# A change to a kernel

A Trainium2 kernel in raw Bass. Each change is traced through the code before it is run; then its result is given, and at the end why.

## The inputs

From the reference program:

~~~python
D_MODEL = 1024
BATCH = 1
SEQ = 256
DEPTH = 2
CONV_CH = D_MODEL // 2
CONV_WIDTH = 31
NSA_HEADS = 8
NSA_KV_HEADS = 2
HEAD_DIM = (D_MODEL // 2) // NSA_HEADS
CMP_BLOCK = 32
CMP_STRIDE = 16
CMP_HIDDEN = 256
SEL_BLOCK = 64
SEL_TOP_N = 16
WINDOW = 512
Q_BLOCK = 128
FORCE_SCORE = 1e4
SHORT_CONV_WIDTH = 3
MEM_LEN = 256
XA_HEADS = 4
XA_HEAD_DIM = D_MODEL // XA_HEADS
N_GROUPS = 4
EXPERTS_PER_GROUP = 8
N_EXPERTS = N_GROUPS * EXPERTS_PER_GROUP
EXPERT_HIDDEN = D_MODEL // 2
EXPERT_TOP_K = 2
DISPATCH_ROWS = 256
DN_ALPHA = (2 * DEPTH) ** 0.25
DN_BETA = (8 * DEPTH) ** -0.25
LN_EPS = 1e-5
NEG_INF = -1e30
KV_COLS = NSA_KV_HEADS * HEAD_DIM
EVEN_SPLIT_SIZES = (CONV_CH, CONV_CH, NSA_HEADS * HEAD_DIM, KV_COLS, KV_COLS, KV_COLS, KV_COLS, KV_COLS, KV_COLS, 3 * NSA_HEADS)
EVEN_IN_COLS = sum(EVEN_SPLIT_SIZES)
kernel_name = 'hybrid_conformer_nsa_shortconv_hmoe'
~~~

The reference program's inputs, by name, type and shape:

~~~text
x: float32 [1, 256, 1024]
mem: float32 [1, 256, 1024]
mem_wk: float32 [1024, 1024]
mem_wv: float32 [1024, 1024]
ev_w_in: float32 [1, 1024, 2328]
ev_conv_w: float32 [1, 31, 512]
ev_conv_b: float32 [1, 512]
ev_cnorm_g: float32 [1, 512]
ev_cnorm_b: float32 [1, 512]
ev_cmp_pe_k: float32 [1, 32, 64]
ev_cmp_w1_k: float32 [1, 2048, 256]
ev_cmp_w2_k: float32 [1, 256, 64]
ev_cmp_pe_v: float32 [1, 32, 64]
ev_cmp_w1_v: float32 [1, 2048, 256]
ev_cmp_w2_v: float32 [1, 256, 64]
ev_w_out: float32 [1, 1024, 1024]
od_w_in: float32 [1, 1024, 3072]
od_conv_w: float32 [1, 3, 1024]
od_w_out: float32 [1, 1024, 1024]
ln_mix_g: float32 [2, 1024]
ln_mix_b: float32 [2, 1024]
xa_wq: float32 [2, 1024, 1024]
xa_wo: float32 [2, 1024, 1024]
ln_xa_g: float32 [2, 1024]
ln_xa_b: float32 [2, 1024]
moe_wg: float32 [2, 1024, 4]
moe_bg: float32 [2, 4]
moe_we: float32 [2, 1024, 4, 8]
moe_be: float32 [2, 4, 8]
moe_w1: float32 [2, 32, 1024, 512]
moe_w3: float32 [2, 32, 1024, 512]
moe_w2: float32 [2, 32, 512, 1024]
ln_ffn_g: float32 [2, 1024]
ln_ffn_b: float32 [2, 1024]
~~~

## The kernel

This version passes the check below. Parts that the changes do not touch are left out, as marked.

~~~python
import math
from contextlib import ExitStack
import concourse.bass as bass
from concourse import mybir
F32 = mybir.dt.float32
BF16 = mybir.dt.bfloat16
U32 = mybir.dt.uint32
I32 = mybir.dt.int32
ACT = mybir.ActivationFunctionType
ALU = mybir.AluOpType
AX = mybir.AxisListType.X
P = 128
D = 1024
S = 256
TT = S // P
KC = D // P
DEPTH = 2
CONV_CH = D // 2
CC = CONV_CH // P
TAPS = 31
PAD = TAPS - 1
HEADS = 8
HD = (D // 2) // HEADS
CMP_STRIDE = 16
NCMP = (S - 32) // CMP_STRIDE + 1
XH = 4
NG = 4
EPG = 8
NE = NG * EPG
# ... lines 30 to 44 left out
class Steps:
    def __init__(self, eng, sem):
        self.eng, self.sem, self.n = eng, sem, 0
    def mark(self, ins):
        ins.then_inc(self.sem, 1)
        self.n += 1
        return self.n
    def wait(self, n=None):
        self.eng.wait_ge(self.sem, self.n if n is None else n)
    def do(self, ins):
        self.mark(ins)
        self.wait()
def program(nc, T, out):
    ctx = ExitStack()
    with ctx:
        def sb(name, shape, dt=F32):
            return ctx.enter_context(nc.sbuf_tensor(name, shape, dt))
        def sem(name):
            return ctx.enter_context(nc.semaphore(name))
# ... lines 64 to 74 left out
            return found
        qT, aT, kT, blocks = views("slot6", (CC, S), (CC, PAD + S), (2, 2 * S), (2, 16, 2, 16))
        prob, probT = views("slot7", (2, 2, 2 * S), (2, 2, TT, S))
        x = sb("x", [P, TT, D])
        xT = sb("xT", [P, KC, S])
        memT, oT = views("slot8", (KC, S), (KC, S))
        qxT = memT
        mem_kT = sb("mem_kT", [P, KC, S])
# ... lines 83 to 88 stand in the diff
        pcT = sb("pcT", [16, 2, S])
        k_cmpT = sb("k_cmpT", [P, 2, 16])
        v_cmp = sb("v_cmp", [16, 2, HD])
        ghidT = sb("ghidT", [P, 2, 64])
        w2c = sb("w2c", [P, 2, 2, HD])
        gates = sb("gates", [P, TT, 24])
        stat = sb("stat", [P, 64])
        scr = sb("scr", [P, 2, S])
        ident = sb("ident", [P, P])
# ... lines 98 to 102 left out
        causal16 = sb("causal16", [P, P], BF16)
        ident16 = sb("ident16", [P, P], BF16)
# ... lines 105 to 113 left out
        cw = sb("cw", [P, TAPS * CC])
# ... lines 115 to 159 left out
        banks = [ctx.enter_context(nc.psum_tensor(f"bank{i}", [P, 512], F32)) for i in range(8)]
# ... lines 161 to 183 left out
        convt_ready = sem("convt_ready")
        a_out = sem("a_out")
        z_ready = sem("z_ready")
        blocks_ready = sem("blocks_ready")
        gelu_tanh = sem("gelu_tanh")
        gelu_out = sem("gelu_out")
        neg_max = sem("neg_max")
        prob_ready = sem("prob_ready")
# ... lines 192 to 197 stand in the diff
        n_ready = sem("n_ready")
        row_scale = [sem(f"row_scale{t}") for t in range(TT)]
        bank_stats = sem("bank_stats")
        act_plain = [sem(f"act_plain{t}") for t in range(TT)]
        dve_plain = sem("dve_plain")
        out_ready = sem("out_ready")
        x_ready = [sem(f"x_ready{t}") for t in range(TT)]
        xT_half = sem("xT_half")
# ... lines 206 to 234 left out
        bank_of, fills, rotation = {}, [0] * 8, [0]
# ... lines 236 to 243 left out
        def claim(pe, key, bank=None):
            b = rotation[0] if bank is None else bank
            if bank is None:
                rotation[0] = (b + 1) % 8
            if fills[b]:
                pe.wait_ge(bank_drained[b], fills[b])
            fills[b] += 1
            bank_of[key] = (b, fills[b])
            return banks[b]
        def filled(ins, key):
            ins.then_inc(bank_filled[bank_of[key][0]], 1)
        def wait_filled(eng, key):
            b, n = bank_of[key]
            eng.wait_ge(bank_filled[b], n)
            return banks[b]
        def drained(ins, key):
            ins.then_inc(bank_drained[bank_of[key][0]], 1)
        def wait_drained(eng, key):
            b, n = bank_of[key]
            eng.wait_ge(bank_drained[b], n)
# ... lines 264 to 270 left out
        def _(sp):
# ... lines 272 to 302 left out
            sp.dma_start(gb[:, :, :], T["mem"][0].rearrange("(t p) d -> p t d", p=P)).then_inc(mem_loaded, 16)
            load_cols("q", T["ev_w_in"][0], 1024)
            sp.dma_start(rows1[0:TAPS * CC, :], T["ev_conv_w"][0].rearrange("j (c p) -> (j c) p", p=P)).then_inc(rows_loaded, 16)
            for c, n in ((C_CB, "ev_conv_b"), (C_CG, "ev_cnorm_g"), (C_CN, "ev_cnorm_b")):
                sp.dma_start(rows2[c:c + CC, :], T[n][0].rearrange("(c p) -> c p", p=P)).then_inc(rows_loaded, 16)
# ... lines 308 to 376 left out
        def _(pe):
            mm = nc.tensor.matmul
# ... lines 379 to 469 left out
            for j in range(2):
                ps = claim(pe, ("q", j))
                for c in range(2):
                    ins = by_weight(None, "q", (2 * j + c) * P, xT, ps[:, c * S:(c + 1) * S], 512)
                filled(ins, ("q", j))
# ... lines 475 to 479 left out
            ps = claim(pe, ("z",))
            for b in range(2):
                for k in range(KC):
                    ins = mm(ps[:, b * S:(b + 1) * S], wkv[:, k, b * P:(b + 1) * P], xT[:, k, :], start=(k == 0), stop=(k == KC - 1))
            filled(ins, ("z",))
            ps = claim(pe, ("k",))
            for b, (w, c0) in enumerate(((wkv, 2 * P), (wkw, 0))):
                for k in range(KC):
                    ins = mm(ps[:, b * S:(b + 1) * S], w[:, k, c0:c0 + P], xT[:, k, :], start=(k == 0), stop=(k == KC - 1))
            filled(ins, ("k",))
            for t in range(TT):
                ps = claim(pe, ("v", t))
                for k in range(KC):
                    mm(ps[:, 0:P], xT[:, k, t * P:(t + 1) * P], wkv[:, k, 3 * P:4 * P], start=(k == 0), stop=(k == KC - 1))
                for k in range(KC):
                    ins = mm(ps[:, P:P + 152], xT[:, k, t * P:(t + 1) * P], wkw[:, k, P:280], start=(k == 0), stop=(k == KC - 1))
                filled(ins, ("v", t))
            signal_release("kv", ("v", TT - 1))
            release(pe.nop(), "kw")
            wait_xT(("mem",))
            for j in range(4):
# ... lines 501 to 503 left out
                ps = claim(pe, ("mk", j))
                for c in range(2):
                    ins = by_weight(None, wkey, ((2 * j + c) % 4) * P, memT, ps[:, c * S:(c + 1) * S], 512)
                filled(ins, ("mk", j))
                if j % 2:
                    signal_release(wkey, ("mk", j))
                if j == 2:
                    pe.wait_ge(consts_ready, 2)
                    ps = claim(pe, ("cmean",))
                    for c in range(CC):
                        pe.wait_ge(conv_ready, c + 1)
                        ins = mm(ps[:, 0:S], onesc[:, :], oT[:, c, :], start=(c == 0), stop=(c == CC - 1))
                    filled(ins, ("cmean",))
            ps = claim(pe, ("cvar",))
            for c in range(CC):
                pe.wait_ge(sq_ready, c + 1)
                ins = mm(ps[:, 0:S], onesc[:, :], aT[:, c, PAD:PAD + S], start=(c == 0), stop=(c == CC - 1))
            filled(ins, ("cvar",))
            pe.wait_ge(blocks_ready, 4)
            ps = claim(pe, ("ch",))
            for b in range(2):
                wait_loaded(pe, f"c{b}")
            for j in range(16):
                for b in range(2):
                    w = slot(f"c{b}").rearrange("p (j n) -> p j n", j=16)
                    ins = mm(ps[b * 32:(b + 1) * 32, 0:S], blocks[:, b, j, :, :].rearrange("p g n -> p (g n)"), w[:, j, :],
                             start=(j == 0), stop=(j == 15))
# ... lines 531 to 578 stand in the diff
                for k in range(KC):
                    ins = mm(ps[:, :], memT[:, k, t * P:(t + 1) * P], w[:, k, :], start=(k == 0), stop=(k == KC - 1))
                filled(ins, ("mv", t, h))
            wait_loaded(pe, "mv0")
            memory_values(0, 0)
            pe.wait_ge(gelu_out, 1)
            ps = claim(pe, ("chT",))
            for c in range(2):
                ins = nc.tensor.transpose(ps[:, c * 64:(c + 1) * 64], ghid[:, c * P:(c + 1) * P], ident[0:64, 0:64])
            filled(ins, ("chT",))
# ... lines 589 to 592 left out
            ps = claim(pe, ("c2",))
            for g in range(2):
                for h in range(2):
                    for r in range(2):
                        mm(ps[r * HD:(r + 1) * HD, g * 16:g * 16 + NCMP], w2c[:, 0, h, :],
                           ghidT[:, h, g * 16:g * 16 + NCMP], start=(h == 0), stop=(h == 1))
            for g in range(2):
                for h in range(2):
                    ins = mm(ps[0:NCMP, 64 + g * HD:64 + (g + 1) * HD], ghidT[:, h, 32 + g * 16:32 + g * 16 + NCMP],
                             w2c[:, 1, h, :], start=(h == 0), stop=(h == 1))
            filled(ins, ("c2",))
# ... lines 604 to 608 left out
            for r in range(2):
                ps = claim(pe, ("sc", r))
                rr = slice(r * HD, (r + 1) * HD)
                for t in range(TT):
                    for c in range(CC):
                        ins = mm(ps[:, (t * CC + c) * 16:(t * CC + c) * 16 + NCMP], qT[rr, c, t * P:(t + 1) * P],
                                 k_cmpT[rr, c // 2, 0:NCMP], start=True, stop=True)
                filled(ins, ("sc", r))
# ... lines 617 to 634 stand in the diff
            for L in range(DEPTH):
                if L == 1:
                    for h in range(2):
                        for part in "chb":
                            wait_loaded(pe, f"od_{part}{h}")
                        for c in range(4):
                            ps = claim(pe, ("odc", 4 * h + c))
                            by_weight(("n", 2) if h == 0 and c == 0 else None, f"od_c{h}", c * P, xT, ps[:, 0:S], 512)
                            filled(by_weight(None, f"od_h{h}", c * P, xT, ps[:, S:2 * S], 512), ("odc", 4 * h + c))
                            ps = claim(pe, ("odb", 4 * h + c))
                            filled(by_weight(None, f"od_b{h}", c * P, xT, ps[:, 0:S], 512), ("odb", 4 * h + c))
# ... lines 646 to 652 left out
                for j in range(4):
# ... lines 654 to 656 left out
                    ps = claim(pe, ("xq", L, j))
                    for c in range(2):
                        ins = by_weight(("n", 3 * L) if j + c == 0 else None, wkey, ((2 * j + c) % 4) * P, xT, ps[:, c * S:(c + 1) * S], 512)
                    filled(ins, ("xq", L, j))
# ... lines 661 to 664 left out
                        wait_drained(pe, ("mk", j))
                        wait_drained(pe, ("mv", j % 2, j // 2))
                def xscores(h):
                    wait_drained(pe, ("xq", L, h))
                    ps = claim(pe, ("xs", L, h))
                    for t in range(TT):
                        for c in range(2):
                            ins = mm(ps[:, t * S:(t + 1) * S], qxT[:, 2 * h + c, t * P:(t + 1) * P],
# ... lines 673 to 679 stand in the diff
                            ins = nc.tensor.transpose(ps[:, (2 * m + t) * P:(2 * m + t + 1) * P],
                                                      prob[:, h % 2, t, m * P:(m + 1) * P], ident[:, :])
                    filled(ins, ("xp", L, h))
                def xweigh(h):
                    wait_drained(pe, ("xp", L, h))
                    ps = claim(pe, ("xo", L, h))
                    for c in range(2):
                        for m in range(2):
                            ins = mm(ps[:, c * S:(c + 1) * S], mem_v[:, m, (2 * h + c) * P:(2 * h + c + 1) * P],
                                     probT[:, h % 2, 0, m, :], start=(m == 0), stop=(m == 1))
                    filled(ins, ("xo", L, h))
                xscores(0)
                for h in range(XH):
                    if h + 1 < XH:
# ... lines 694 to 697 left out
                xweigh(XH - 1)
                for h in range(XH):
# ... lines 700 to 702 left out
                def logits(t):
                    ps = claim(pe, ("lg", L, t))
                    for h, ks in HALVES:
                        wait_drained(pe, (("n", 3 * L + 1), t, h))
                        for k in ks:
                            ins = mm(ps[:, 0:NG + NE], xT[:, k, t * P:(t + 1) * P], wr[:, L, k, :], start=(k == 4), stop=(k == 3))
                    filled(ins, ("lg", L, t))
# ... lines 710 to 712 left out
                acc = [claim(pe, ("f", 3 * L + 2, q), bank=q) for q in range(Q)]
                for t in range(TT):
                    pe.wait_ge(x_ready[t], 3 * L + 2)
                def start_sum(q):
                    n = D // Q
                    mm(acc[q][:, :], residual[:, :], x[:, :, q * n:(q + 1) * n], start=True, stop=False, skip_group_check=True)
                start_sum(0)
                start_sum(1)
                rotation[0] = 4
                ps = claim(pe, ("pos", L))
                pe.wait_ge(bank_drained[7], fills[7])
                pe.wait_ge(mask_ready, TT * (L + 1))
                mm(ps[:, 0:NE], tri[:, :], mask[:, 0, :], start=True, stop=True)
                mm(ps[:, NE:2 * NE], tri[:, :], mask[:, 1, :], start=True, stop=False)
                filled(mm(ps[:, NE:2 * NE], ones[:, :], mask[:, 0, :], start=False, stop=True), ("pos", L))
                bX, b1, _, bY = banks[4:8]
                for t in range(TT):
                    ins = mm(bY[0:NE, 0:ROUNDS], mask[:, t, :], ones[:, 0:ROUNDS], start=(t == 0), stop=(t == TT - 1))
# ... lines 731 to 735 left out
                rotation[0] = 4
                qs = [slice(q * CAP, (q + 1) * CAP) for q in range(Q)]
                def gather_tile(d, t):
                    w = D // Q
                    for q in range(Q):
                        ins = mm(bX[qs[q], 0:w], d[:, t, :], x[:, t, q * w:(q + 1) * w], start=(t == 0), stop=(t == TT - 1))
# ... lines 742 to 778 left out
                mm(bY[0:1, 64 + NE:64 + 2 * NE], units_of[:, :], tri[0:NE, 0:NE], start=True, stop=True).then_inc(first_ready, 1)
# ... lines 780 to 826 left out
        def gain_bias(st, v, i, t):
# ... lines 828 to 831 left out
            nc.vector.tensor_tensor(x[:, t, :], x[:, t, :], gb[:, 1, :], ALU.add).then_inc(x_ready[t], 1)
        def row_rstd(v, i, t, groups):
            nc.vector.bn_aggr(out=mv[:, t, :], in_=bn[:, t, 0:groups, :].rearrange("p a b -> p (a b)")).then_inc(ln_stats, 1)
        def to_xT(st, v, i, t):
# ... lines 836 to 839 left out
            drained(ins, (("n", i), t, 1))
        def norm_dve(st, v, i, between=None, behind=None):
            if i == 0:
                v.wait_ge(small_loaded, 16 * 12)
            def stats(t, h):
# ... lines 845 to 849 left out
                drained(nc.vector.scalar_tensor_tensor(out=xx, in0=xx, scalar=ALPHA, in1=ps[:, :], op0=ALU.mult, op1=ALU.add), key)
# ... lines 851 to 880 left out
        def moe_norm_dve(st, v, i):
# ... lines 882 to 898 left out
            if i < LAST:
                v.wait_ge(row_scale[1], L + 1)
                for q in range(2):
# ... lines 902 to 905 left out
                    v.sem_inc(bank_drained[bank_of[("f", i, q)][0]], 1)
# ... lines 907 to 910 left out
            else:
                v.wait_ge(gb_loaded, 32 * (i + 1))
                for t in range(TT):
                    for h in range(2):
# ... lines 915 to 917 left out
                        nc.vector.tensor_tensor(x[:, t, hh], x[:, t, hh], gb[:, 1, hh], ALU.add).then_inc(out_ready, 1)
        def moe_norm_act(a, i):
# ... lines 920 to 931 left out
            if i < LAST:
                a.wait_ge(act_plain[1], Q // 2 * (L + 1))
                for q in (2, 3):
                    a.sem_inc(bank_drained[bank_of[("f", i, q)][0]], 1)
        def norm_act(a, i):
            for t in range(TT):
# ... lines 938 to 941 left out
                drained(ins, (("n", i), t, 0))
        @block.vector
        def _(v):
            st = Steps(v, dve_step)
            tt, ts, stt, cp = nc.vector.tensor_tensor, nc.vector.tensor_scalar, nc.vector.scalar_tensor_tensor, nc.vector.tensor_copy
# ... lines 947 to 952 left out
            for t in range(TT):
                for h in range(2):
                    if h:
                        ps = wait_filled(v, (("x",), t, h))
                        drained(cp(xT[:, 4 * h:4 * h + 4, t * P:(t + 1) * P], ps[:, :].rearrange("p (k s) -> p k s", k=4)), (("x",), t, h))
            for c in range(CC):
                v.wait_ge(sig_ready, c + 1)
                ps = banks[bank_of[("a", c)][0]]
                drained(stt(out=aT[:, c, PAD:PAD + S], in0=scr[:, c % 2, :], scalar=1.0, in1=ps[:, 0:S], op0=ALU.add, op1=ALU.mult), ("a", c))
            ps = wait_filled(v, ("cols",))
            ts(cw[:, 0:TAPS * CC], ps[:, 0:TAPS * CC], 0.5, None, ALU.mult)
            drained(cp(cols[:, :], ps[:, P:P + C_ALL]), ("cols",))
            wait_drained(v, ("cols",))
            for t in range(TT):
                ps = wait_filled(v, (("mem",), t, 1))
                drained(cp(memT[:, 4:8, t * P:(t + 1) * P], ps[:, :].rearrange("p (k s) -> p k s", k=4)), (("mem",), t, 1))
# ... lines 969 to 978 left out
            for k in range(TAPS):
                for c in range(CC):
# ... lines 981 to 985 left out
                    st.wait(base + (k - 1) * CC + c + 1)
# ... lines 987 to 997 left out
            for c in range(CC):
                ins = tt(oT[:, c, :], oT[:, c, :], ps[:, 0:S], ALU.subtract)
                if c < CC - 1:
                    st.mark(ins)
            drained(ins, ("cmean",))
            wait_drained(v, ("cmean",))
            for c in range(CC):
                tt(aT[:, c, PAD:PAD + S], oT[:, c, :], oT[:, c, :], ALU.mult).then_inc(sq_ready, 1)
            wait_drained(v, ("cvar",))
            st.do(nc.vector.reciprocal(scr[:, 1, :], scr[:, 0, :]))
            for c in range(CC):
                st.mark(tt(oT[:, c, :], oT[:, c, :], scr[:, 1, :], ALU.mult))
            st.wait()
            for c in range(CC):
                ts(oT[:, c, :], oT[:, c, :], cols[:, C_CG + c:C_CG + c + 1], cols[:, C_CN + c:C_CN + c + 1],
                   ALU.mult, ALU.add).then_inc(convn_ready, 1)
            for c in range(CC):
                v.wait_ge(convt_ready, c + 1)
                st.mark(stt(out=oT[:, c, :], in0=aT[:, c, PAD:PAD + S], scalar=1.0, in1=oT[:, c, :], op0=ALU.add, op1=ALU.mult))
            st.wait()
            for c in range(CC):
                ts(oT[:, c, :], oT[:, c, :], 0.5, None, ALU.mult).then_inc(a_out, 1)
            ps = wait_filled(v, ("ch",))
            hv, hh, gt = ps[0:64, 0:S], ghid, gtmp
            st.do(cp(hh, hv))
            st.do(tt(gt, hh, hh, ALU.mult))
            st.do(ts(gt, gt, GELU_A, 1.0, ALU.mult, ALU.add))
            drained(tt(gt, gt, hh, ALU.mult), ("ch",))
# ... lines 1026 to 1029 left out
            st.do(ts(gates[:, :, :], gates[:, :, :], 0.5, 0.5, ALU.mult, ALU.add))
            st.wait(zeros_set)
            v.wait_ge(consts_ready, 2)
            gv = gates[:, :, :].rearrange("p t (h b) -> p t h b", b=3)
            for r in range(2):
                ps = wait_filled(v, ("sc", r))
                for t in range(TT):
                    sv = ps[:, t * 64:(t + 1) * 64].rearrange("p (c n) -> p c n", n=16)[:, :, 0:NCMP]
                    pv = pc[:, t, :, :].rearrange("p (c r) n -> p r c n", r=2)[:, r, :, 0:NCMP]
                    ins = tt(pv, sv, cbias[:, t, 0:NCMP].unsqueeze(1).to_broadcast([P, CC, NCMP]), ALU.add)
                    if t == 0:
                        st.mark(ins)
                drained(ins, ("sc", r))
                wait_drained(v, ("sc", r))
            pcv = pc[:, :, :, 0:NCMP]
            mx = stat[:, 0:16].rearrange("p (t h) -> p t h", t=TT)
            sm = stat[:, 16:32].rearrange("p (t h) -> p t h", t=TT)
            st.do(nc.vector.tensor_reduce(mx, pcv, AX, ALU.max))
            for t in range(TT):
                ins = tt(pc[:, t, :, 0:NCMP], pc[:, t, :, 0:NCMP], mx[:, t, :].unsqueeze(2).to_broadcast([P, HEADS, NCMP]), ALU.subtract)
                if t == 0:
                    st.mark(ins)
            ins.then_inc(cmax, 1)
            v.wait_ge(cexp, 1)
            st.do(nc.vector.tensor_reduce(sm, pcv, AX, ALU.add))
            st.do(nc.vector.reciprocal(sm, sm))
            st.do(tt(sm, sm, gv[:, :, :, 0], ALU.mult))
            for t in range(TT):
                w = pc[:, t, :, 0:NCMP]
                st.do(tt(w, w, sm[:, t, :].unsqueeze(2).to_broadcast([P, HEADS, NCMP]), ALU.mult))
                ins = tt(w, w, cmask[:, t, 0:NCMP].unsqueeze(1).to_broadcast([P, HEADS, NCMP]), ALU.mult)
# ... lines 1061 to 1093 stand in the diff
                    for c in range(KC):
                        pch = wait_filled(v, ("odc", c))
                        v.wait_ge(od_c, c + 1)
                        ub = aT[:, c % 2, PAD - 2:PAD + S]
                        st.do(tt(aT[:, c % 2, PAD:PAD + S], scr[:, c % 2, :], pch[:, S:2 * S], ALU.mult))
                        w = [cols[:, C_OD + 8 * k + c:C_OD + 8 * k + c + 1] for k in range(3)]
                        drained(ts(u[:, :], ub[:, 2:2 + S], w[2], None, ALU.mult), ("odc", c))
                        wait_drained(v, ("odc", c))
                        for k in (1, 0):
                            st.do(stt(out=u[:, :], in0=ub[:, k:k + S], scalar=w[k], in1=u[:, :], op0=ALU.mult, op1=ALU.add))
                        ps = wait_filled(v, ("odb", c))
                        drained(tt(oT[:, c, :], u[:, :], ps[:, 0:S], ALU.mult), ("odb", c))
                norm_dve(st, v, 3 * L)
                def x_in(h):
                    ps = wait_filled(v, ("xs", L, h))
                    o = 32 + 8 * (h % 2)
                    nc.vector.tensor_reduce(stat[:, o:o + 2], ps[:, :].rearrange("p (t k) -> p t k", t=2), AX, ALU.max, negate=True).then_inc(neg_max, 1)
                def x_out(h):
                    o = 32 + 8 * (h % 2)
                    wait_drained(v, ("xs", L, h))
                    s2 = stat[:, o + 2:o + 4]
                    st.do(nc.vector.reciprocal(s2, s2))
                    pv = prob[:, h % 2, :, 0:S]
                    tt(pv, pv, s2.unsqueeze(2).to_broadcast([P, 2, S]), ALU.mult).then_inc(prob_ready, 1)
                x_in(0)
                for h in range(XH):
                    x_out(h)
                    if h + 1 < XH:
                        x_in(h + 1)
                    ps = wait_filled(v, ("xp", L, h))
                    drained(cp(probT[:, h % 2, 0, :, :], ps[:, :].rearrange("p (m s) -> p m s", m=2)), ("xp", L, h))
                fam = families[L]
                def group_logits(t):
# ... lines 1127 to 1129 left out
                    st.do(tt(g8[:, t, 0:NG], ps[:, 0:NG], rbias[:, L, 0:NG], ALU.add))
                    drained(tt(lg[:, t, :, :], ps[:, NG:NG + NE].rearrange("p (g e) -> p g e", g=NG),
                               rbias[:, L, NG:NG + NE].rearrange("p (g e) -> p g e", g=NG), ALU.add), ("lg", L, t))
                    st.do(nc.vector.max(top[:, t, 0, :], g8[:, t, :]))
                    st.do(nc.vector.max_index(topi[:, t, 0, :], top[:, t, 0, :], g8[:, t, :]))
                def one_group(t):
                    st.do(cp(topf[:, t, 0, 0:1], topi[:, t, 0, 0:1]))
                    st.do(ts(other[:, t, :], iota[:, 0:NG], topf[:, t, 0, 0:1], NEG, ALU.not_equal, ALU.mult))
                    wait_drained(v, ("lg", L, t))
                    st.do(tt(lg[:, t, :, :], lg[:, t, :, :], other[:, t, :].unsqueeze(2).to_broadcast([P, NG, EPG]), ALU.add))
                def two_experts(t):
                    every = lg[:, t, :, :].rearrange("p g e -> p (g e)")
                    st.do(nc.vector.max(top[:, t, 1, :], every))
                    st.do(nc.vector.max_index(topi[:, t, 1, :], top[:, t, 1, :], every))
                    st.do(cp(topf[:, t, 1, 0:2], topi[:, t, 1, 0:2]))
                    st.do(tt(e01[:, t, :, :], iota[:, 0:NE].unsqueeze(1).to_broadcast([P, 2, NE]),
                             topf[:, t, 1, 0:2].unsqueeze(2).to_broadcast([P, 2, NE]), ALU.is_equal))
                    tt(mask[:, t, :], e01[:, t, 0, :], e01[:, t, 1, :], ALU.add).then_inc(mask_ready, 1)
# ... lines 1148 to 1153 left out
                tt(rs[:, 2, :], top[:, :, 1, 1], top[:, :, 1, 0], ALU.subtract).then_inc(eexp_in, 1)
                def column(t_, e):
                    return t_[:, :, bass.ds(e, 1)] if not isinstance(e, int) else t_[:, :, e:e + 1]
                def build(e, r):
                    at_ = slice(1, 1 + CAP) if isinstance(r, int) else bass.ds(r * CAP + 1, CAP)
                    tt(disp, iota[:, at_].unsqueeze(1).to_broadcast([P, TT, CAP]),
                       column(place, e).to_broadcast([P, TT, CAP]), ALU.is_equal).then_inc(fam.disp_built, 1)
                def weight(e):
                    tt(dispg, disp.unsqueeze(2).to_broadcast([P, TT, Q, CAP]),
                       column(gate, e).unsqueeze(3).to_broadcast([P, TT, Q, CAP]), ALU.mult).then_inc(fam.disp_gated, 1)
                def take(fam, xg):
                    nc.vector.transpose(xg, banks[4][:, 0:S].rearrange("p (q k) -> p k q", k=KC)).then_inc(fam.gathered, 1)
                def silu_in(fam):
                    stt(out=glu, in0=th, scalar=1.0, in1=banks[5][0:P // 2, 0:S], op0=ALU.add, op1=ALU.mult).then_inc(fam.glu_done, 1)
# ... lines 1168 to 1182 left out
                pv = ps[:, 0:2 * NE].rearrange("p (t e) -> p t e", t=TT)
                v.wait_ge(mask_ready, TT * (L + 1))
                drained(stt(out=place[:, :, :], in0=pv, scalar=1.0, in1=mask[:, :, :], op0=ALU.add, op1=ALU.mult), ("pos", L))
# ... lines 1186 to 1189 left out
                nc.vector.tensor_reduce(units_of[:, :], beyond[:, :], AX, ALU.add).then_inc(units_of_ready, 1)
                v.wait_ge(first_ready, L + 1)
                cp(units[0:1, L, :, 0:NE], banks[7][0:1, 64:64 + 2 * NE].rearrange("p (f e) -> p f e", f=2)).then_inc(units_ready, 1)
# ... lines 1193 to 1230 left out
        def _(a):
            st = Steps(a, act_step)
            act, cp = nc.scalar.activation, nc.scalar.copy
            for t in range(TT):
                ps = wait_filled(a, (("x",), t, 0))
                drained(cp(xT[:, 0:4, t * P:(t + 1) * P], ps[:, :].rearrange("p (k s) -> p k s", k=4)), (("x",), t, 0))
            for c in range(CC):
# ... lines 1238 to 1241 left out
            for t in range(TT):
                ps = wait_filled(a, (("mem",), t, 0))
                drained(cp(memT[:, 0:4, t * P:(t + 1) * P], ps[:, :].rearrange("p (k s) -> p k s", k=4)), (("mem",), t, 0))
            a.wait_ge(consts_ready, 2)
            cp(causal16[:, :], causal[:, :])
            cp(ident16[:, :], ident[:, :]).then_inc(masks16_ready, 1)
            for j in range(2):
                ps = wait_filled(a, ("q", j))
                drained(nc.scalar.mul(qT[:, 2 * j:2 * j + 2, :], ps[:, :].rearrange("p (c s) -> p c s", c=2), HD ** -0.5), ("q", j))
            ps = wait_filled(a, ("z",))
            zp = ps[:, :].rearrange("p (b s) -> p b s", b=2)
            for g in range(2):
                gg = slice(g * HD, (g + 1) * HD)
                cp(z[0:HD, :, g, :], zp[gg, :, :]).then_inc(z_ready, 1)
                cp(z[HD:P, :, g, 0:S - 1], zp[gg, :, 1:S]).then_inc(z_ready, 1)
            ps = wait_filled(a, ("k",))
            a.wait_ge(z_ready, 4)
            a.sem_inc(bank_drained[bank_of[("z",)][0]], 1)
            for g in range(2):
                for r_ in range(2):
                    ins = cp(kT[r_ * HD:(r_ + 1) * HD, g, :], ps[g * HD:(g + 1) * HD, :])
            drained(ins, ("k",))
            for t in range(TT):
                ps = wait_filled(a, ("v", t))
                cp(v_sb[:, t, :, :], ps[:, 0:2 * P].rearrange("p (b n) -> p b n", b=2))
                ins = act(gates[:, t, :], ps[:, 2 * P:2 * P + 24], ACT.Tanh, scale=0.5)
                drained(ins, ("v", t))
            for j in range(4):
                ps = wait_filled(a, ("mk", j))
                drained(nc.scalar.mul(mem_kT[:, 2 * j:2 * j + 2, :], ps[:, :].rearrange("p (c s) -> p c s", c=2), (D // XH) ** -0.5), ("mk", j))
            ps = wait_filled(a, ("cvar",))
            drained(act(scr[:, 0, :], ps[:, 0:S], ACT.Sqrt, bias=eps[:, :]), ("cvar",))
            for c in range(CC):
                a.wait_ge(convn_ready, c + 1)
# ... lines 1276 to 1294 stand in the diff
            evac_mv(0, 0)
            ps = wait_filled(a, ("chT",))
            drained(cp(ghidT[:, :, :], ps[:, 0:P].rearrange("p (c n) -> p c n", c=2)), ("chT",))
            evac_mv(1, 0)
            ps = wait_filled(a, ("c2",))
            nc.scalar.mul(k_cmpT[:, :, 0:NCMP], ps[:, 0:32].rearrange("p (g n) -> p g n", g=2)[:, :, 0:NCMP], 0.5)
            drained(nc.scalar.mul(v_cmp[0:NCMP, :, :], ps[0:NCMP, 64:64 + 2 * HD].rearrange("p (g n) -> p g n", g=2), 0.5), ("c2",))
# ... lines 1302 to 1319 stand in the diff
                if L == 1:
                    for c in range(KC):
                        ps = wait_filled(a, ("odc", c))
                        if c >= 2:
                            wait_drained(a, ("odc", c - 2))
                        cp(scr[:, c % 2, :], ps[:, 0:S]).then_inc(od_c, 1)
                if L == 0:
                    a.wait_ge(small_loaded, 16 * 12)
                norm_act(a, 3 * L)
                for j in range(4):
                    ps = wait_filled(a, ("xq", L, j))
# ... lines 1331 to 1337 stand in the diff
                    act(prob[:, h % 2, 0, 0:S], ps[:, 0:S], ACT.Exp, bias=stat[:, o:o + 1], accum_out=stat[:, o + 2:o + 3])
                    drained(act(prob[:, h % 2, 1, 0:S], ps[:, S:2 * S], ACT.Exp, bias=stat[:, o + 1:o + 2], accum_out=stat[:, o + 3:o + 4]), ("xs", L, h))
                def evac_xo(h):
                    ps = wait_filled(a, ("xo", L, h))
                    drained(cp(oT[:, 2 * h:2 * h + 2, :], ps[:, :].rearrange("p (c s) -> p c s", c=2)), ("xo", L, h))
                xexps(0)
                for h in range(XH):
                    if h + 1 < XH:
# ... lines 1346 to 1348 left out
                evac_xo(XH - 1)
                norm_act(a, 3 * L + 1)
                a.wait_ge(gexp_in, L + 1)
                for t in range(TT):
                    ins = act(esum[:, t, :], g8[:, t, 0:NG], ACT.Exp, bias=rs[:, 0, t:t + 1], accum_out=rs[:, 1, t:t + 1])
                    if t == 0:
                        st.mark(ins)
                ins.then_inc(gexp, 1)
                a.wait_ge(eexp_in, L + 1)
                act(rs[:, 3, :], rs[:, 2, :], ACT.Exp).then_inc(eexp, 1)
                def first_half(fam, n1):
                    a.wait_ge(fam.hid_done, n1)
                    act(th, banks[5][0:P // 2, 0:S], ACT.Tanh, scale=0.5).then_inc(fam.tanh_done, 1)
                def second_half(fam, n1, cb, yy):
                    a.wait_ge(fam.comb_done, n1)
                    cp(cb, banks[7][:, S:2 * S]).then_inc(fam.comb_ready, 1)
                    a.wait_ge(fam.y_done, n1)
                    cp(yy, banks[7][:, 0:D // Q]).then_inc(fam.y_ready, 1)
# ... lines 1367 to 1383 left out
        def _(g):
            st = Steps(g, pool_step)
            ms, sel = nc.gpsimd.memset, nc.gpsimd.affine_select
            st.do(ms(ident[:, :], 0.0))
            sel(out=ident[:, :], in_=ident[:, :], compare_op=ALU.not_equal, fill=1.0, base=0,
                pattern=[[-1, P]], channel_multiplier=1).then_inc(consts_ready, 1)
            g.wait_ge(consts_ready, 1)
            st.do(nc.gpsimd.tensor_scalar(residual[:, :], ident[:, :], ALPHA, None, ALU.mult))
# ... lines 1392 to 1399 left out
            for m in range(2):
                for s, n in enumerate(("ln_mix", "ln_xa", "ln_ffn")):
                    dst = lngT[:, :, m, :].rearrange("p (l s) k -> p s l k", s=3)[:, s, :, :]
                    g.dma_start(dst, T[f"{n}_{'gb'[m]}"].rearrange("l (p k) -> p l k", k=KC)).then_inc(small_loaded, 16)
            g.dma_start(rbias[:, :, 0:NG], T["moe_bg"].unsqueeze(0).to_broadcast([P, DEPTH, NG])).then_inc(bias_loaded, 16)
            g.dma_start(rbias[:, :, NG:NG + NE], T["moe_be"].rearrange("l g e -> l (g e)").unsqueeze(0).to_broadcast([P, DEPTH, NE])).then_inc(bias_loaded, 16)
# ... lines 1406 to 1416 left out
            st.do(ms(cbias[:, :, :], 0.0))
# ... lines 1418 to 1422 left out
            def load_gb(i):
                n = ("ln_mix", "ln_xa", "ln_ffn")[i % 3]
                for m in range(2):
                    g.dma_start(gb[:, m, :], T[f"{n}_{'gb'[m]}"][i // 3:i // 3 + 1, :].to_broadcast([P, D])).then_inc(gb_loaded, 16)
            def norm(i):
                for t in range(TT):
                    g.wait_ge(ln_stats, 2 * i + t + 1)
                    st.do(nc.gpsimd.tensor_scalar(vare[:, t, :], mv[:, t, 1:2], EPS, None, ALU.add))
# ... lines 1431 to 1436 stand in the diff
                if i + 1 < LN_COUNT:
                    for t in range(TT):
                        g.wait_ge(x_ready[t], i + 1)
                    load_gb(i + 1)
_OUTS = [((1, S, D), "float32")]
def kernel(**inputs):
    import numpy as _np
# ... lines 1444 to 1457 left out
~~~

## The check

Each version is built for the chip and then run in the instruction-level simulator with its race detector on. The run must end, and the outputs must be finite and agree with the reference within bounds. A version can fail by a data race, a semaphore race, a deadlock, NaN or inf, wrong values, a read of memory that it has not written, or a refusal by the build. The simulator fills memory that was never written with NaN and refuses most reads of bytes that still belong to an earlier tile.

## Change 1, to the kernel above

~~~diff
--- before.py
+++ after.py
@@ -83,6 +83,7 @@
         mem_v = sb("mem_v", [P, TT, D])
         gb = sb("gb", [P, 2, D])
         v_sb = sb("v_sb", [P, TT, 2, P])
+        weights = (prob, gb[:, :, :].rearrange("p r (t n) -> p r t n", t=2))
         z = prob[:, 0:1, :, :].rearrange("p o a (b s) -> p (o a) b s", b=2)
         ghid, gtmp = probT[0:64, 0, 0, 0, :], probT[0:64, 0, 0, 1, :]
         pc = sb("pc", [P, TT, HEADS, 16])
@@ -192,6 +193,7 @@
         cmax = sem("cmax")
         cexp = sem("cexp")
         cprob = sem("cprob")
+        half_scored = sem("half_scored")
         od_c = sem("od_c")
         ln_stats = sem("ln_stats")
         ln_rstd = sem("ln_rstd")
@@ -531,48 +533,58 @@
             filled(ins, ("ch",))
             signal_release("c0", ("ch",))
             release(pe.nop(), "c1")
-            def scores(h):
-                c, r = h // 2, h % 2
-                rr = slice(r * HD, (r + 1) * HD)
-                kk = kT[rr, c // 2, :].rearrange("p (b k) -> p b k", b=2)
-                for t in range(TT):
-                    n = (t + 1) * P
-                    ps = claim(pe, ("s", h, t))
-                    mm(ps[:, 0:2 * n], qT[rr, c, t * P:(t + 1) * P], kk[:, :, 0:n], start=True, stop=False)
+            SCORES, TURNED, MIXED = (0, 1, 2), (3, 4, 5, 6), 7
+            def scores(c):
+                rows = [slice(r * HD, (r + 1) * HD) for r in range(2)]
+                keys = [kT[rows[r], c // 2, :].rearrange("p (b k) -> p b k", b=2) for r in range(2)]
+                ps = claim(pe, ("s", c, 0), bank=SCORES[0])
+                for r in range(2):
+                    mm(ps[:, r * S:(r + 1) * S], qT[rows[r], c, 0:P], keys[r][:, :, 0:P], start=True, stop=False)
+                    ins = mm(ps[:, r * S:(r + 1) * S], ident16[:, :], causal16[:, :].unsqueeze(1).to_broadcast([P, 2, P]),
+                             start=False, stop=True)
+                    if r == 0:
+                        ins.then_inc(half_scored, 1)
+                        pe.wait_ge(half_scored, c + 1)
+                filled(ins, ("s", c, 0))
+                pss = [claim(pe, ("s", c, 1 + r), bank=SCORES[1 + r]) for r in range(2)]
+                for r in range(2):
+                    mm(pss[r][:, :], qT[rows[r], c, P:S], keys[r][:, :, :], start=True, stop=False)
+                for r in range(2):
+                    late = pss[r][:, :].rearrange("p (b k) -> p b k", b=2)[:, :, P:S]
+                    filled(mm(late, ident16[:, :], causal16[:, :].unsqueeze(1).to_broadcast([P, 2, P]), start=False, stop=True),
+                           ("s", c, 1 + r))
+            def attend(c):
+                ps = [claim(pe, ("pT", c, i), bank=TURNED[i]) for i in range(4)]
+                pb = weights[c % 2]
+                pe.wait_ge(prob_ready, 2 * c + 1)
+                for r in range(2):
                     for b in range(2):
-                        o = b * n + t * P
-                        ins = mm(ps[:, o:o + P], ident16[:, :], causal16[:, :], start=False, stop=(b == 1))
-                    filled(ins, ("s", h, t))
-            def attend(h):
-                c, r = h // 2, h % 2
+                        nc.tensor.transpose(ps[r][:, b * P:(b + 1) * P], pb[:, r, 0, b * P:(b + 1) * P], ident[:, :])
+                    for t in range(TT):
+                        ins = nc.tensor.transpose(ps[r][0:16, (2 + t) * P:(3 + t) * P], pc[:, t, 2 * c + r, :], ident[:, :])
+                    filled(ins, ("pT", c, r))
+                pe.wait_ge(prob_ready, 2 * c + 2)
+                for r in range(2):
+                    for b in range(2):
+                        for kt in range(2):
+                            ins = nc.tensor.transpose(ps[2 + r][:, (2 * b + kt) * P:(2 * b + kt + 1) * P],
+                                                      pb[:, r, 1, b * S + kt * P:b * S + (kt + 1) * P], ident[:, :])
+                    filled(ins, ("pT", c, 2 + r))
+            def weigh(c):
                 g = c // 2
-                pT = claim(pe, ("pT", h, 0))
-                pU = claim(pe, ("pT", h, 1))
-                pe.wait_ge(prob_ready, 2 * h + 1)
+                gg = slice(g * HD, (g + 1) * HD)
+                ps = claim(pe, ("o", c), bank=MIXED)
+                po = [ps[r * HD:(r + 1) * HD, 0:S] for r in range(2)]
+                for i in range(4):
+                    wait_drained(pe, ("pT", c, i))
                 for b in range(2):
-                    nc.tensor.transpose(pT[:, b * P:(b + 1) * P], prob[:, h % 2, 0, b * P:(b + 1) * P], ident[:, :])
-                for t in range(TT):
-                    ins = nc.tensor.transpose(pT[0:16, (2 + t) * P:(3 + t) * P], pc[:, t, h, :], ident[:, :])
-                filled(ins, ("pT", h, 0))
-                pe.wait_ge(prob_ready, 2 * h + 2)
-                for b in range(2):
-                    for kt in range(2):
-                        ins = nc.tensor.transpose(pU[:, (2 * b + kt) * P:(2 * b + kt + 1) * P],
-                                                  prob[:, h % 2, 1, b * S + kt * P:b * S + (kt + 1) * P], ident[:, :])
-                filled(ins, ("pT", h, 1))
-            def weigh(h):
-                c, r = h // 2, h % 2
-                g = c // 2
-                ps = claim(pe, ("o", c)) if r == 0 else banks[bank_of[("o", c)][0]]
-                po = ps[r * HD:(r + 1) * HD, 0:S]
-                wait_drained(pe, ("pT", h, 0))
-                wait_drained(pe, ("pT", h, 1))
-                for b in range(2):
-                    mm(po, v_sb[:, 0, b, g * HD:(g + 1) * HD], probT[:, h % 2, b, 0, :], start=(b == 0), stop=False)
-                    mm(po[:, P:S], v_sb[:, 1, b, g * HD:(g + 1) * HD], probT[:, h % 2, b, 1, P:S], start=False, stop=False)
-                ins = mm(po, v_cmp[0:NCMP, g, :], pcT[0:NCMP, h % 2, :], start=False, stop=True)
-                if r == 1:
-                    filled(ins, ("o", c))
+                    for r in range(2):
+                        mm(po[r], v_sb[:, 0, b, gg], probT[:, r, b, 0, :], start=(b == 0), stop=False)
+                    for r in range(2):
+                        mm(po[r][:, P:S], v_sb[:, 1, b, gg], probT[:, r, b, 1, P:S], start=False, stop=False)
+                for r in range(2):
+                    ins = mm(po[r], v_cmp[0:NCMP, g, :], pcT[0:NCMP, r, :], start=False, stop=True)
+                filled(ins, ("o", c))
             def memory_values(t, h):
                 w = slot(f"mv{h}").rearrange("p (k n) -> p k n", k=KC)
                 ps = claim(pe, ("mv", t, h))
@@ -617,18 +629,20 @@
             wait_drained(pe, ("k",))
             pe.wait_ge(masks16_ready, 1)
             scores(0)
+            rotation[0] = 3
             memory_values(1, 1)
             signal_release("mv1", ("mv", 1, 1))
             for t in range(TT):
                 wait_drained(pe, ("v", t))
             pe.wait_ge(cprob, 1)
-            for h in range(HEADS):
-                if h + 1 < HEADS:
-                    scores(h + 1)
-                attend(h)
-                if h > 0:
-                    weigh(h - 1)
-            weigh(HEADS - 1)
+            for c in range(CC):
+                if c + 1 < CC:
+                    scores(c + 1)
+                if c > 0:
+                    weigh(c - 1)
+                attend(c)
+            weigh(CC - 1)
+            rotation[0] = 0
             pe.wait_ge(a_out, CC)
             for c in range(CC):
                 wait_drained(pe, ("o", c))
@@ -673,7 +687,7 @@
                                      mem_kT[:, 2 * h + c, :], start=(c == 0), stop=(c == 1))
                     filled(ins, ("xs", L, h))
                 def xattend(h):
-                    pe.wait_ge(prob_ready, 2 * HEADS + L * XH + h + 1)
+                    pe.wait_ge(prob_ready, 2 * CC + L * XH + h + 1)
                     ps = claim(pe, ("xp", L, h))
                     for m in range(2):
                         for t in range(TT):
@@ -1061,33 +1075,38 @@
                 if t == 0:
                     st.mark(ins)
             ins.then_inc(cprob, 1)
-            def soft_in(h, t):
+            def soft_in(c):
+                o = 32 + 16 * (c % 2)
+                ps = wait_filled(v, ("s", c, 0))
+                nc.vector.tensor_reduce(stat[:, o:o + 4], ps[:, :].rearrange("p (n k) -> p n k", n=4), AX, ALU.max, negate=True).then_inc(neg_max, 1)
+                for r in range(2):
+                    ps = wait_filled(v, ("s", c, 1 + r))
+                    nc.vector.tensor_reduce(stat[:, o + 8 + 2 * r:o + 10 + 2 * r], ps[:, :].rearrange("p (b k) -> p b k", b=2),
+                                            AX, ALU.max, negate=True).then_inc(neg_max, 1)
+            def soft_out(c, t):
                 n = (t + 1) * P
-                ps = wait_filled(v, ("s", h, t))
-                sv = ps[:, 0:2 * n].rearrange("p (b k) -> p b k", b=2)
-                o = 32 + 8 * (h % 2) + 4 * t
-                nc.vector.tensor_reduce(stat[:, o:o + 2], sv, AX, ALU.max, negate=True).then_inc(neg_max, 1)
-            def soft_out(h, t):
-                n = (t + 1) * P
-                o = 32 + 8 * (h % 2) + 4 * t
-                wait_drained(v, ("s", h, t))
-                s2 = stat[:, o + 2:o + 4]
+                o = 32 + 16 * (c % 2) + 8 * t
+                if t == 0:
+                    wait_drained(v, ("s", c, 0))
+                else:
+                    wait_drained(v, ("s", c, 1))
+                    wait_drained(v, ("s", c, 2))
+                s2 = stat[:, o + 4:o + 8]
                 st.do(nc.vector.reciprocal(s2, s2))
-                st.do(tt(s2, s2, gv[:, t, h, 1:3], ALU.mult))
-                pv = prob[:, h % 2, t, 0:2 * n].rearrange("p (b k) -> p b k", b=2)
-                tt(pv, pv, s2.unsqueeze(2).to_broadcast([P, 2, n]), ALU.mult).then_inc(prob_ready, 1)
-            def evac_pU(h):
-                ps = wait_filled(v, ("pT", h, 1))
-                drained(cp(probT[:, h % 2, :, :, P:S], ps[:, :].rearrange("p (b k q) -> p b k q", b=2, k=2)), ("pT", h, 1))
-            soft_in(0, 0)
-            soft_in(0, 1)
-            for h in range(HEADS):
-                soft_out(h, 0)
-                soft_out(h, 1)
-                if h + 1 < HEADS:
-                    soft_in(h + 1, 0)
-                    soft_in(h + 1, 1)
-                evac_pU(h)
+                s2 = s2.rearrange("p (r b) -> p r b", r=2)
+                st.do(tt(s2, s2, gv[:, t, 2 * c:2 * c + 2, 1:3], ALU.mult))
+                pv = weights[c % 2][:, :, t, 0:2 * n].rearrange("p r (b k) -> p r b k", b=2)
+                tt(pv, pv, s2.unsqueeze(3).to_broadcast([P, 2, 2, n]), ALU.mult).then_inc(prob_ready, 1)
+            def evac_pU(c):
+                ps = wait_filled(v, ("pT", c, 2))
+                drained(cp(probT[:, 0, :, :, P:S], ps[:, :].rearrange("p (b k q) -> p b k q", b=2, k=2)), ("pT", c, 2))
+            soft_in(0)
+            for c in range(CC):
+                soft_out(c, 0)
+                soft_out(c, 1)
+                if c + 1 < CC:
+                    soft_in(c + 1)
+                evac_pU(c)
             for L in range(DEPTH):
                 if L == 1:
                     st.do(nc.vector.memset(aT[:, 0:2, PAD - 2:PAD], 0.0))
@@ -1276,19 +1295,38 @@
                 act(aT[:, c, PAD:PAD + S], oT[:, c, :], ACT.Tanh, scale=0.5).then_inc(convt_ready, 1)
             wait_drained(a, ("ch",))
             act(gtmp, gtmp, ACT.Tanh, scale=GELU_B).then_inc(gelu_tanh, 1)
-            def exps(h, t):
-                n = (t + 1) * P
-                o = 32 + 8 * (h % 2) + 4 * t
-                a.wait_ge(neg_max, 2 * h + t + 1)
-                if h >= 2:
-                    wait_filled(a, ("pT", h - 2, t))
-                ps = banks[bank_of[("s", h, t)][0]]
-                act(prob[:, h % 2, t, 0:n], ps[:, 0:n], ACT.Exp, bias=stat[:, o:o + 1], accum_out=stat[:, o + 2:o + 3])
-                drained(act(prob[:, h % 2, t, n:2 * n], ps[:, n:2 * n], ACT.Exp, bias=stat[:, o + 1:o + 2], accum_out=stat[:, o + 3:o + 4]), ("s", h, t))
-            def evac_pT(h):
-                ps = wait_filled(a, ("pT", h, 0))
-                st.mark(cp(probT[:, h % 2, :, 0, 0:P], ps[:, 0:2 * P].rearrange("p (b q) -> p b q", b=2)))
-                drained(cp(pcT[:, h % 2, :], ps[0:16, 2 * P:4 * P]), ("pT", h, 0))
+            def exps(c):
+                o = 32 + 16 * (c % 2)
+                pb = weights[c % 2]
+                a.wait_ge(neg_max, 3 * c + 1)
+                if c >= 2:
+                    for i in range(4):
+                        wait_filled(a, ("pT", c - 2, i))
+                if c == 1:
+                    for t in range(TT):
+                        wait_filled(a, (("mem",), t, 1))
+                ps = banks[bank_of[("s", c, 0)][0]]
+                for r in range(2):
+                    for b in range(2):
+                        k = 2 * r + b
+                        ins = act(pb[:, r, 0, b * P:(b + 1) * P], ps[:, k * P:(k + 1) * P], ACT.Exp,
+                                  bias=stat[:, o + k:o + k + 1], accum_out=stat[:, o + 4 + k:o + 5 + k])
+                drained(ins, ("s", c, 0))
+                for r in range(2):
+                    a.wait_ge(neg_max, 3 * c + 2 + r)
+                    ps = banks[bank_of[("s", c, 1 + r)][0]]
+                    for b in range(2):
+                        k = 8 + 2 * r + b
+                        ins = act(pb[:, r, 1, b * S:(b + 1) * S], ps[:, b * S:(b + 1) * S], ACT.Exp,
+                                  bias=stat[:, o + k:o + k + 1], accum_out=stat[:, o + 4 + k:o + 5 + k])
+                    drained(ins, ("s", c, 1 + r))
+            def evac_pT(c):
+                for r in range(2):
+                    ps = wait_filled(a, ("pT", c, r))
+                    st.mark(cp(probT[:, r, :, 0, 0:P], ps[:, 0:2 * P].rearrange("p (b q) -> p b q", b=2)))
+                    drained(cp(pcT[:, r, :], ps[0:16, 2 * P:4 * P]), ("pT", c, r))
+                ps = wait_filled(a, ("pT", c, 3))
+                drained(cp(probT[:, 1, :, :, P:S], ps[:, :].rearrange("p (b k q) -> p b k q", b=2, k=2)), ("pT", c, 3))
             def evac_mv(t, h):
                 ps = wait_filled(a, ("mv", t, h))
                 drained(cp(mem_v[:, t, h * 512:(h + 1) * 512], ps[:, :]), ("mv", t, h))
@@ -1302,18 +1340,15 @@
             evac_mv(0, 1)
             a.wait_ge(cmax, 1)
             act(pc[:, :, :, 0:NCMP], pc[:, :, :, 0:NCMP], ACT.Exp).then_inc(cexp, 1)
-            exps(0, 0)
-            exps(0, 1)
+            exps(0)
             evac_mv(1, 1)
-            for h in range(HEADS):
-                if h + 1 < HEADS:
-                    exps(h + 1, 0)
-                    exps(h + 1, 1)
-                evac_pT(h)
-                if h % 2 == 0 and h >= 2:
-                    c = h // 2 - 1
-                    ps = wait_filled(a, ("o", c))
-                    drained(cp(oT[:, CC + c, :], ps[:, 0:S]), ("o", c))
+            for c in range(CC):
+                if c + 1 < CC:
+                    exps(c + 1)
+                if c > 0:
+                    ps = wait_filled(a, ("o", c - 1))
+                    drained(cp(oT[:, CC + c - 1, :], ps[:, 0:S]), ("o", c - 1))
+                evac_pT(c)
             ps = wait_filled(a, ("o", CC - 1))
             drained(cp(oT[:, 2 * CC - 1, :], ps[:, 0:S]), ("o", CC - 1))
             for L in range(DEPTH):
@@ -1331,7 +1366,7 @@
                     drained(cp(qxT[:, 2 * j:2 * j + 2, :], ps[:, :].rearrange("p (c s) -> p c s", c=2)), ("xq", L, j))
                 def xexps(h):
                     o = 32 + 8 * (h % 2)
-                    a.wait_ge(neg_max, 2 * HEADS + L * XH + h + 1)
+                    a.wait_ge(neg_max, 3 * CC + L * XH + h + 1)
                     if h >= 2:
                         wait_filled(a, ("xp", L, h - 2))
                     ps = banks[bank_of[("xs", L, h)][0]]
@@ -1431,6 +1466,8 @@
                     nc.gpsimd.tensor_tensor(rstd[:, t, :], vare[:, t, :], half[:, t:t + 1], ALU.pow).then_inc(ln_rstd, 1)
             wait_filled(g, (("mem",), 0, 1))
             wait_filled(g, (("mem",), 1, 1))
+            for i in range(4):
+                wait_filled(g, ("pT", CC - 1, i))
             load_gb(0)
             for i in range(LN_COUNT):
                 norm(i)
~~~

### Trace

1. The diff in order.
 - `weights = (prob, gb...)`: `gb` [P,2,1024] viewed as [P,2,2,512], the shape of `prob`. No storage is added.
 - `half_scored`: one new semaphore.
 - PE `scores/attend/weigh`: per head pair c (CC = 4). Scores in banks 0-2, turned weights in 3-6, output in 7.
 - PE driver: `rotation[0] = 3`, then 0 afterwards; `weigh(c-1)` now precedes `attend(c)`.
 - `xattend`: threshold `2 * CC`. `xexps`: `3 * CC`.
 - DVE `soft_in/soft_out/evac_pU`: per pair, stat offsets `32 + 16 * (c % 2)`.
 - ACT `exps/evac_pT` and its loop: per pair.
 - Pool: four extra waits before `load_gb(0)`.

2. Counters. `soft_in(c)` increments `neg_max` three times, so 12 over four pairs, equal to `3 * CC`. `soft_out` runs twice per pair and increments `prob_ready` 8 times, equal to `2 * CC`. ACT waits at 3c+1, 3c+2, 3c+3; PE waits at 2c+1, 2c+2. They agree.

3. Stat columns. For c odd, o = 48. Negated maxima t=0 are at 48..51, sums at 52..55 (`o + 4 + k`, k = 0..3); maxima t=1 at 56..59, sums at 60..63 (k = 8..11). `soft_out` at t=1 has o = 56 and reads 60:64. The width 64 is met exactly. Could ACT's sums for c=2 overwrite columns DVE still reads for c=0? ACT first needs neg_max >= 7, made by `soft_in(2)` after `soft_out(0, *)` and `soft_out(1, *)`. Could `soft_in(2)` overwrite maxima ACT still uses? DVE's `wait_drained` on all of s(0) came earlier. Closed.

4. Shapes. Bank 0 is laid out (r, b, 128); `exps` reads column k*P with k = 2r+b, and the reduce uses n=4. Banks 1 and 2 are (b, 256), and `late` selects columns P:S of each b, the diagonal block that the old `o = b * n + t * P` named. `gv[:, t, 2c:2c+2, 1:3]` is [P,2,2], matching `s2` viewed as (r b). The scaling multiply has three free dimensions, r, b, n, with the last of in1 broadcast; `dispg` in the unchanged code is a multiply of the same rank, [P, TT, Q, CAP], so the build takes it.

5. Scores in bank 0. Rows 0-63 and 64-127 are different row tiles, and the Trainium skill's PSUM page says that two row tiles must not write one bank at once. Between r=0 and r=1 stand `ins.then_inc(half_scored, 1)` and `pe.wait_ge(half_scored, c + 1)`, attached to the full-height ident matmul. Its completion implies the earlier r=0 matmul's, as matmuls complete in program order. One increment per pair makes the count c+1. Then r=1's `start=True` clears the whole bank's bits, but r=0's sum is finished and its data stays. For t=1 the two row tiles write banks 1 and 2 separately, and each later ident matmul spans all rows. Closed.

6. Output in bank 7. Does interleaving r=0 and r=1 let one start clear the other's bits? `po[0]` is partitions 0-63 and `po[1]` 64-127. Zero regions go by quadrant on trn2, so the groups are independent. The unchanged "ch" loop also interleaves two partition groups in one bank without skipping the group check, so that check does not refuse it. Each group ends with a full-width stop.

7. Waits in the loop, by hand.
 - Before: PE claims banks 0-2 for `scores(0)`; their earlier contents (sc, ch, mv and so on) are drained by DVE and ACT ahead of `soft_in(0)` and `exps(0)`. `memory_values(1,1)` takes bank 3; ACT drains it after `exps(0)`.
 - c=0: PE `scores(1)` needs s(0) drained by `exps(0)`. DVE `soft_out(0)` then lets `attend(0)` go on. ACT `exps(1)` needs `soft_in(1)`, which needs `scores(1)`: already issued. ACT `evac_pT(0)` and DVE `evac_pU(0)` follow.
 - c=1: `scores(2)` needs `exps(1)`; `weigh(0)` needs pT(0,0..3) drained; `attend(1)` needs `soft_out(1)`. ACT: `exps(2)`, then o(0), filled by `weigh(0)`, then `evac_pT(1)`. None waits on something later in a cycle.
 - c=3: no scores; `weigh(2)` needs pT(2) drained and o(1) drained, both from ACT's trip 2. `weigh(3)` claims bank 7 after o(2), which ACT drains in trip 3 before `evac_pT(3)`. The last o(3) is drained after the loop. No deadlock.

8. `probT` and `pcT` are now single-buffered across pairs. Can `evac_pT(c)` overwrite what `weigh(c-1)` reads? ACT waits for filled o(c-1) first. DVE's `evac_pU(c)` has no such wait; it waits for filled pT(c,2), whose transposes follow `weigh(c-1)` on PE. The Trainium skill's TensorE page states that matmuls complete in program order, so the increment comes after those reads. Closed by the new order `weigh(c - 1)` before `attend(c)`. `ghid`/`gtmp` in `probT` are read by the chT transposes, earlier still on PE.

9. `prob` for c=0 now covers `prob[:, 1]` early. Its old content is z in `prob[:, 0]`. Blocks are read by PE after `blocks_ready`, before `scores(0)`, and ACT's `exps(0)` comes after neg_max 1. The `mv1` weights, 4096 words, cannot lie in slot7, where `ghid` was live earlier. For c >= 2 `exps` waits for all four pT(c-2) fills before overwriting.

10. `gb` as weights[1]. First write: `exps(1)` at c=1, after filled ("mem",),0,1 and 1,1. Those are the same waits that guarded the Pool's overwrite of `gb`. Does h=1 finish last? The transposing lines are left out; the Pool's DMA rested on the same pair, which the race detector accepted. Next owner: `load_gb(0)` now waits for pT(3, 0..3) filled, the last PE reads of `gb`; ACT and DVE writes of c=3 precede these through `prob_ready`. Pool's printed work after those waits is only `load_gb` and norms, so nothing in attention waits on it.

11. PSUM sharing between readers. ACT enters bank 0 only after neg_max 3c+1, and bank 1+r after 3c+2+r, so DVE has left each bank. PE reclaims after `bank_drained`. Changed rotation after the loop is absorbed by `claim`, which waits for every earlier fill; the `("f", 3 * L + 2, q)` claims name their banks and wait too. The expert banks' own left-out lines cannot be checked, though bank 7 is waited for explicitly.

12. Cross attention reuse: `xexps(0)` writes `prob[:, 0]` after ACT has seen pT(3,3), later on PE than any read of pair 2; stat 32..43 were last used by pair 2, which both engines have passed.

13. No fault was found. The riskiest new access is ACT writing exponentials into `gb`, closed on one side by the wait on ("mem",), t, 1 and on the other by `wait_filled(g, ("pT", CC - 1, i))`. The next is the single `probT`, closed by the o(c-1) wait and PE order. The forecast is a pass, with small doubt left for unprinted lines.

Verdict before the run: it passes the check (chance of passing: 86 in 100).

### Result

The version passed the check. It also gave the right result on a Trainium2 chip.

## Why change 1 passed

A near version failed with a data race:

~~~text
PsumBankConflict: PSUM bank conflict (core 0): PE WRITE(bank0) and the earlier PE WRITE(bank0) both use PSUM bank 0, partitions 0-31, and nothing orders them: the earlier instruction is PE instruction #357 and engine PE is only synchronized with PE instructions through #356. PSUM collision: two Tensor Engine matmuls from different row tiles (stationary operands at SBUF partitions 0 and 64, tiling mode 64x128) write the same PSUM bank quadrant (partitions 0-127 and 0-127) without ordering. The PE array runs different row tiles of one tiling mode concurrently; on trn2 this is NRT error 1004 (PSUM_COLLISION) at 4 or more fp32 columns per matmul and silently wrong sums at 1-2 columns.
[cut]
~~~

From that version to this one:

~~~diff
--- before.py
+++ after.py
@@ -194,4 +194,5 @@
         cexp = sem("cexp")
         cprob = sem("cprob")
+        half_scored = sem("half_scored")
         od_c = sem("od_c")
         ln_stats = sem("ln_stats")
@@ -542,4 +543,7 @@
                     ins = mm(ps[:, r * S:(r + 1) * S], ident16[:, :], causal16[:, :].unsqueeze(1).to_broadcast([P, 2, P]),
                              start=False, stop=True)
+                    if r == 0:
+                        ins.then_inc(half_scored, 1)
+                        pe.wait_ge(half_scored, c + 1)
                 filled(ins, ("s", c, 0))
                 pss = [claim(pe, ("s", c, 1 + r), bank=SCORES[1 + r]) for r in range(2)]
~~~

The riskiest place is bank 0 in `scores(c)`: both heads of a pair now write one PSUM bank. Their stationary operands, `qT[rows[r], c, 0:P]`, start at SBUF partitions 0 and 64, so they are different row tiles, and both outputs cover all 128 partitions.

The rule is in the message and in the Trainium skill's PSUM page: different row tiles of one tiling mode must not write one bank and quadrant unsynchronised, and software has to order them.

The line that orders them is `pe.wait_ge(half_scored, c + 1)`, fed by `ins.then_inc(half_scored, 1)` on the ident matmul of r=0. There is one increment per pair, so c + 1 is exact. The skill states that matmuls complete in program order, so this completion covers the r=0 score matmul before it.

The near version lacks exactly the semaphore and this pair of calls. Its run reports PE WRITE(bank0) against PE WRITE(bank0), operands at partitions 0 and 64, with PE synchronised only through #356 and the earlier write #357. That write is likely the r=0 score matmul and the later one r=1's; the message does not name the lines.

For t=1 the heads use banks 1 and 2. The kernel before the change gave each (h, t) its own claimed bank.

The trace in hindsight. Step 5 decided it: it found the two row tiles in bank 0 and closed them with `pe.wait_ge(half_scored, c + 1)`.

Step 7 is false in "both from ACT's trip 2": ("pT", 2, 2) is drained by DVE in `evac_pU(2)`; ACT drains 0, 1, 3 and o(1). No deadlock follows.

Step 8 is false in "`ghid`/`gtmp` in `probT` are read by the chT transposes": these read only `ghid`; ACT's Tanh reads `gtmp`.

Step 9's "cannot lie in slot7" is a guess about left-out slot placement. Steps 10 and 11 lean on left-out lines: the mem transposes and the expert banks. The pass settles these doubts for the simulator; the chip result was right too.

To carry over. When a change puts matmuls of one tiling mode whose stationary operands start at different SBUF partitions into one PSUM bank and quadrant, look for a completion wait or an explicit drain on the Tensor Engine between them, even if their columns are disjoint.
